# A change to a kernel

A Trainium2 kernel in raw Bass. Each change is traced through the code before it is run; then its result is given, and at the end why.

## The inputs

From the reference program:

~~~python
D_MODEL = 2048
BATCH = 1
SEQ = 256
DEPTH = 1
DEC_BATCH = 8
DEC_SEQ = 1
PAST_LEN = 2048
PAGE_SIZE = 128
D_MIX = D_MODEL
W_LRU = D_MIX // 2
W_SSD = D_MIX - W_LRU
LRU_HEADS = 16
LRU_BLOCK = W_LRU // LRU_HEADS
LRU_C = 8.0
SSD_HEAD_DIM = 64
SSD_HEADS = W_SSD // SSD_HEAD_DIM
SSD_GROUPS = 2
SSD_HPG = SSD_HEADS // SSD_GROUPS
SSD_STATE = 128
SSD_CHUNK = 128
CONV_W = 4
SSD_CONV_DIM = W_SSD + 2 * SSD_GROUPS * SSD_STATE
IN_COLS = 2 * W_LRU + W_SSD + SSD_CONV_DIM + SSD_HEADS
D_FF = 5632
N_MOD = 9
EPS = 1e-6
kernel_name = "hymba_style_rglru_ssd_macaron_decoder_step"
~~~

The reference program's inputs, by name, type and shape:

~~~text
x_prompt: float32 [1, 256, 2048]
x_sample: float32 [8, 1, 2048]
c_prompt: float32 [1, 2048]
c_sample: float32 [8, 2048]
state_lru_h: float32 [1, 8, 1024]
state_lru_conv: float32 [1, 8, 3, 1024]
state_ssm: float32 [1, 8, 16, 64, 128]
state_ssd_conv: float32 [1, 8, 3, 1536]
w_ada: float32 [1, 2048, 18432]
b_ada: float32 [1, 18432]
g_ffn1: float32 [1, 2048]
w_up1: float32 [1, 2048, 11264]
w_down1: float32 [1, 5632, 2048]
g_mix: float32 [1, 2048]
w_in: float32 [1, 2048, 4624]
lru_conv_w: float32 [1, 4, 1024]
lru_conv_b: float32 [1, 1024]
lru_wa: float32 [1, 16, 64, 64]
lru_ba: float32 [1, 1024]
lru_wi: float32 [1, 16, 64, 64]
lru_bi: float32 [1, 1024]
lru_lambda: float32 [1, 1024]
ssd_conv_w: float32 [1, 4, 1536]
ssd_conv_b: float32 [1, 1536]
ssd_dt_bias: float32 [1, 16]
ssd_A_log: float32 [1, 16]
ssd_D: float32 [1, 16]
ssd_norm_g: float32 [1, 1024]
w_out: float32 [1, 2048, 2048]
g_ffn2: float32 [1, 2048]
w_up2: float32 [1, 2048, 11264]
w_down2: float32 [1, 5632, 2048]
w_ada_f: float32 [2048, 4096]
b_ada_f: float32 [4096]
g_final: float32 [2048]
~~~

## The kernel

This version passes the check below. Parts that the changes do not touch are left out, as marked.

~~~python
from contextlib import ExitStack
import concourse.bass as bass
from concourse import mybir
F32 = mybir.dt.float32
F32R = mybir.dt.float32r
ALU = mybir.AluOpType
ACT = mybir.ActivationFunctionType
AX_X = mybir.AxisListType.X
P = 128
D = 2048
KD = D // P
NT = 256
NB = 8
COLS = NT + NB
FF = 5632
KF = FF // P
NCHUNK = 2
KC = KF // NCHUNK
UPS = KC // 2
QS = KD // 4
UNITS = QS * UPS
DNS = KD // 2
W = 1024
KW = W // P
# ... lines 25 to 31 left out
PAIR = 256
# ... lines 33 to 36 left out
SH1, SC1, G1, SH2, SC2, G2, SH3, SC3, G3, SHF, SCF = range(11)
S_FF1 = 0
S_XBC = S_FF1 + NCHUNK * (UPS + DNS)
S_DT = S_XBC + 1
S_LRU = S_XBC + KX // 4 + 1
S_Z = S_LRU + KW // 2
S_OUT = S_Z + KW // 4
S_FF2 = S_OUT + KD // 4
# ... lines 45 to 47 left out
PIECES = {
# ... lines 49 to 63 left out
def packed(blocks):
    at, copies, row = {}, [], 0
    for name, n in blocks:
        at[name] = row
        done = 0
# ... lines 69 to 77 left out
E_TILES = 4
# ... lines 79 to 87 left out
class Chain:
    def __init__(self, eng, sem):
        self.eng, self.sem, self.n = eng, sem, 0
    def add(self, ins):
        ins.then_inc(self.sem, 1)
        self.n = self.n + 1
        return self.n
    def wait(self, n=None):
        self.eng.wait_ge(self.sem, self.n if n is None else n)
    def link(self, ins):
        self.add(ins)
        self.wait()
def build(nc, ins, outs):
    with ExitStack() as ctx:
        def sb(name, shape, dt=F32):
            return ctx.enter_context(nc.sbuf_tensor(name, shape, dt))
        def sem(name):
            return ctx.enter_context(nc.semaphore(name))
        x = sb("x", [P, KD, COLS])
        h_hi = sb("h_hi", [P, KD, COLS], F32R)
        h_lo = sb("h_lo", [P, KD, COLS], F32R)
# ... lines 109 to 112 left out
        mods = sb("mods", [P, 11, KD, 9])
        gain = sb("gain", [P, KD, 9])
        ident = sb("ident", [P, P])
        tri = sb("tri", [P, P])
        ones = sb("ones", [P, P])
        cT = sb("cT", [P, KD, 32])
        eps = sb("eps", [P, 1])
        rstd = sb("rstd", [P, COLS])
        sumsq = sb("sumsq", [P, 2, COLS])
        part = sb("part", [P, 2, COLS])
        part2 = sb("part2", [P, 2, COLS])
        samp = sb("samp", [P, KD, NB])
        silu_g = sb("silu_g", [P, 2, COLS])
        ntile = sb("ntile", [P, 4, NT])
# ... lines 127 to 132 left out
        def layout(entries):
            at, made = base, []
            for name, shape, dt in entries:
# ... lines 136 to 139 left out
                at += -(-size // 32) * 32
            assert at <= base + room, (entries[0][0], at - base, room)
            return made
# ... lines 143 to 148 stand in the diff
        latebuf = mods[:, 5:11, :, :].rearrange("p a k r -> p (a k r)")[
            :, 0:(ROW_TILES - E_TILES) * P].rearrange("p (t n) -> p t n", n=P)
        _, acc_g, acc_u = layout([
# ... lines 152 to 183 left out
        b4, b5, b6, b7 = (ctx.enter_context(nc.psum_tensor(f"b{n}", [P, 512], F32))
# ... lines 185 to 190 left out
        piece_used = sem("piece_used")
        drained = [sem("drained_even"), sem("drained_odd")]
        ada_used, ada_copied = sem("ada_used"), sem("ada_copied")
        ada_turned, mod_ready = sem("ada_turned"), sem("mod_ready")
# ... lines 195 to 200 left out
        sumsq_ready, sumsq_spread, std_ready = sem("sumsq_ready"), sem("sumsq_spread"), sem("std_ready")
        aff_ready, hhi_ready, h_ready = sem("aff_ready"), sem("hhi_ready"), sem("h_ready")
# ... lines 203 to 206 left out
        mix_init, gates_zero, gates_in = sem("mix_init"), sem("gates_zero"), sem("gates_in")
# ... lines 208 to 239 left out
        def smallcol(name, n, at=0):
# ... lines 241 to 256 left out
        plan.append(("dt", S_DT, 1, 1, e + 1, o + 1, None))
        e, o = e + 2, o + 1
        for what, n, at in (("xbc", KX // 4 - 1, S_DT + 1), ("lru", S_Z - S_LRU, S_LRU),
                            ("z", S_OUT - S_Z, S_Z), ("out", S_FF2 - S_OUT, S_OUT)):
            for t in range(n):
                plan.append((what, at + t, 1, 1, e, o, t + (what == "xbc")))
# ... lines 263 to 271 stand in the diff
        products_at, vec_ends = {}, {}
        for s in sorted(per_step):
            a = len(step_of)
            products_at[s] = range(a, a + per_step[s])
            assert a // KD == (a + per_step[s] - 1) // KD
            step_of += [s] * per_step[s]
            if len(step_of) % KD == 0:
                vec_ends[s] = a // KD
# ... lines 280 to 286 stand in the diff
                return None, 3 * (QS - 1) + i
            return (q + 1, i) if i < 8 else (None, 3 * q + i - 8)
        slot_landed, stream_landed = [32] * 4, []
        for n in range(40):
            slot_landed[n % 4] += 16 if stream(n)[0] is None else 32
            stream_landed.append(slot_landed[n % 4])
# ... lines 293 to 297 left out
        N1 = QS * 5
        N2 = N1 + KD + 1
        AFF_FINAL = N2 + KW + (KD + 1) + 1
        HHI_FINAL = N2 + 2 * KW + (KD + 1)
        PIECE_KIND = {"up": "full", "down": "down", "dt": "dt", "xbc": "full", "lru": "full",
# ... lines 303 to 316 left out
        def unit_source(seg, i, k, j):
            kind, _, _, per, _, _, what = seg
            if kind == "up":
                f, c = what
                col = (c * UPS + i) * PAIR + (0 if j < 2 else FF)
                return w_up[f][:, 8 * (j % 2):8 * (j % 2) + 8, col:col + PAIR]
            if kind == "down":
                f, c = what
                k0 = c * KC + sum(PIECES["down"][:2 * j])
                nk = sum(PIECES["down"][2 * j:2 * j + 2])
# ... lines 327 to 337 stand in the diff
        def quarter_columns(q, i, v):
            return w_ada[:, 2 * i:2 * i + 2, v * D + q * 512:v * D + (q + 1) * 512]
        def quarter_slot(i):
            return (ada, first)[i // 4][:, i % 4, :].rearrange("p (v k n) -> p v k n", k=2, v=2)
        def raw_piece(m, kind):
            n, wide = PIECES[kind][m], WIDE[kind]
            first = PIECES[kind][m - 1] if m % 2 else 0
# ... lines 345 to 353 left out
        def cin_filled(idx):
            _, par, before = pair_of_conv(idx)
            return drained[par], before + 1
# ... lines 357 to 377 left out
        def _(sp):
            def ada_load(a):
                vec, k = divmod(a, KD)
                sp.wait_ge(ada_used, a - 3)
# ... lines 382 to 391 left out
            for u in range(UNITS):
# ... lines 393 to 395 left out
                if 0 <= n < 40:
                    sp.wait_ge(ada_used, n + (5 if n >= 4 else 1))
                    q, i = stream(n)
                    if q is None:
                        sp.dma_start(ada[:, n % 4, :], w_ada[:, i, G1 * D:(G1 + 1) * D]).then_inc(ada_landed[n % 4], 16)
# ... lines 401 to 411 left out
            for n, seg in enumerate(plan):
                kind, s_first, _, per, _, _, what = seg
                for i, _ in turns(seg):
                    for k in range(per):
                        s = at_step(seg, i, k)[0]
                        for j in range(4):
# ... lines 418 to 422 left out
                            if j == 2:
                                for a in loads_at.get(s, ()):
                                    if a == G3 * KD:
                                        sp.wait_ge(h_ready, 3 * KD)
# ... lines 427 to 440 left out
        def _(pool):
# ... lines 442 to 445 left out
            ch.link(pool.memset(ones[:, :], 1.0))
            pool.memset(eps[:, :], EPS)
            pool.memset(cT[:, :, :], 0.0)
# ... lines 449 to 454 stand in the diff
            pool.memset(gates_w[:, :, :, :], 0.0).then_inc(gates_zero, 1)
            def history(idx):
                name, t, kk = ("state_ssd_conv", 2 * idx, KX) if idx < 6 else \
# ... lines 458 to 514 left out
        def _(act):
            ch = Chain(act, act_chain)
            A = nc.scalar.activation
            def hi_piece(s, m, kind):
                v = s * 8 + m
                act.wait_ge((u_landed if s < UPS and m % 2 else w_landed)[m // 2], s * 16 + 16)
                if v >= 4:
                    act.wait_ge(piece_used, v - 3)
                A(split_view(w_hi, m, kind), raw_piece(m, kind), ACT.Copy).then_inc(hi_done, 1)
            def pieces_ahead(s, j, kind, nxt):
                for m in (2 * j + 3, 2 * j + 4):
                    if m == 3 and s in NORM_STEPS:
                        continue
                    if m < 8:
                        hi_piece(s, m, kind)
                    elif nxt is not None:
# ... lines 531 to 537 stand in the diff
            def quarter_hi(q, inserts):
                ks = slice(4 * q, 4 * q + 4)
                act.wait_ge(aff_ready, 5 * q + 1)
                A(h_hi[:, ks, NT:COLS], samp[:, ks, :], ACT.Copy).then_inc(hhi_ready, 1)
                for kk in range(4):
                    act.wait_ge(aff_ready, 5 * q + 2 + kk)
                    A(h_hi[:, 4 * q + kk, 0:NT], ntile[:, kk, :], ACT.Identity,
                      bias=mods[:, SH1, 4 * q + kk, 0:1]).then_inc(hhi_ready, 1)
                    for m in inserts.get(kk, ()):
                        hi_piece(0, m, "full")
            def norm_std(n, width):
# ... lines 549 to 560 stand in the diff
                act.dma_start(xrows[:, c, :], ins["x_prompt"][0, c * P:(c + 1) * P, :]).then_inc(x_rows, 16)
            row_copies(act, [c for c in ROW_COPIES if C_TILES <= c[2] < E_TILES], early_rows)
            act.wait_ge(rows_placed, 1)
            act.wait_ge(consts_ready, 1)
            A(cT[:, :, 0:9], small[:, 0:9 * KD].rearrange("p (r k) -> p k r", k=KD), ACT.Silu).then_inc(c_ready, 1)
            for b in range(KD // 2):
# ... lines 567 to 570 left out
                A((part, part2)[b % 2][:, :, :], x[:, 2 * b:2 * b + 2, :], ACT.Square).then_inc(square_made, 1)
# ... lines 572 to 574 left out
            def conv_first(idx):
                step, par, before = pair_of_conv(idx)
                r = idx % 2
                act.wait_ge(piece_used, 8 * step + (8 if par else 4))
# ... lines 579 to 584 left out
                A(windows(r)[:, :, :, CW - 1], main[:, 2 * par:2 * par + 2, NT:COLS], ACT.Copy).then_inc(drained[par], 1)
                act.wait_ge(drained[par], before + 1)
# ... lines 587 to 618 left out
            def spread_copy(n, dst):
# ... lines 620 to 622 left out
                A(dst.rearrange("p b n -> p (b n)"), b7[:, :], ACT.Copy).then_inc(spread_done, 1)
            def act_tasks(kind, t, j):
                u = 4 * t + j
                if kind == "dt" and j == 3:
# ... lines 627 to 630 left out
                    for gt, name in enumerate(("lru_wa", "lru_wi")):
                        for half in range(2):
                            o64 = 64 * half
                            act.dma_start(gates_w[o64:o64 + 64, gt, :, o64:o64 + 64],
                                          ins[name][0].rearrange("(t q) i j -> q i t j", q=2)[half]).then_inc(gates_in, 16)
                if kind == "xbc":
# ... lines 637 to 648 left out
                    if u == 9:
# ... lines 650 to 652 left out
                        A(sp4[0:NB, 0:NHEAD], dA[0:NB, 2, :], ACT.Exp).then_inc(decl_ready, 1)
                if kind in ("lru", "z"):
# ... lines 655 to 661 left out
                    if r == 2:
                        for g in range(2):
                            act.wait_ge(st_made, 1)
                            A(s0t[:, g * 512:(g + 1) * 512], (b5, b6)[g][:, :], ACT.Copy).then_inc(st_placed, 1)
                    if r == 3:
                        act.wait_ge(st_made, 2)
                        for g in range(2):
                            A(s0[:, 4 * g:4 * g + 4, :], (b5, b6)[g][:, :].rearrange("p (t n) -> p t n", n=P),
                              ACT.Copy).then_inc(st_placed, 1)
# ... lines 671 to 692 left out
                if (kind == "lru" and j == 0 and t) or (kind == "z" and u == 0):
                    q = t - 1 if kind == "lru" else 3
                    act.wait_ge(piece_used, 8 * (S_LRU + q) + 8)
                    if q:
                        act.wait_ge(out_l_ready, q)
                    A(gel[:, :, :], main[:, 2:4, 0:COLS], ACT.Gelu_apprx_tanh).then_inc(drained[1], 1)
# ... lines 699 to 706 stand in the diff
                    par = p_ % 2
                    act.wait_ge(piece_used, 8 * Z_AT[p_ // 2][0] + (8 if par else 4))
                    act.wait_ge(out_l_ready, 4)
                    if p_:
                        act.wait_ge(sz_ready, p_)
# ... lines 712 to 719 stand in the diff
                        A(h_hi[:, KW + k, :], xbc[:, k, :], ACT.Copy).then_inc(hhi_ready, 1)
                if kind == "out":
                    if u == 2:
                        act.wait_ge(out_turned, 2)
                        A(outrow[:, 0:4, :], b5[:, :].rearrange("p (a n) -> p a n", n=P), ACT.Copy)
                        A(outrow[:, 4, :], b6[:, 0:P], ACT.Copy).then_inc(out_rows_ready, 1)
                        act.wait_ge(out_rows_ready, 1)
                        for name, r, tile, at, m in OUT_COPIES:
                            dst = outs[name].rearrange({3: "a b c -> (a b c)", 4: "a b c d -> (a b c d)"}[
                                len(outs[name].shape)]).rearrange("(r p) -> r p", p=P)
                            act.dma_start(dst[r:r + m, :], outrow[at:at + m, tile, :]).then_inc(stored, 16)
# ... lines 731 to 737 left out
            for u in range(UNITS):
# ... lines 739 to 746 left out
                if q == 0:
                    act.wait_ge(piece_used, 2 * u + 1)
                    A(acc_g[:, two, :], main[:, 0:2, 0:COLS], ACT.Copy).then_inc(drained[0], 1)
                    act.wait_ge(piece_used, 2 * u + 2)
                    A(acc_u[:, two, :], main[:, 2:4, 0:COLS], ACT.Copy).then_inc(drained[1], 1)
# ... lines 752 to 759 left out
                if q == QS - 1:
                    act.wait_ge(drained[0], u + 1)
                    act.wait_ge(act_ready, pair)
                    A(silu_g[:, :, :], acc_g[:, two, :], ACT.Silu).then_inc(silu_made, 1)
            for n, seg in enumerate(plan):
                kind, s_first, count, per, _, _, what = seg
                nxt = last_kind(n)
                for i, last in turns(seg):
                    for k in range(per):
                        s, e_, o_, par = at_step(seg, i, k)
                        follows = nxt if last and k == per - 1 else PIECE_KIND[kind]
                        for j in range(4):
                            pieces_ahead(s, j, PIECE_KIND[kind], follows)
                            if kind == "up" and j == 1:
                                act.wait_ge(piece_used, s * 8 + 4)
                                act.wait_ge(drained[1], o_)
                                A(silu_g[:, :, :], main[:, 0:2, 0:COLS], ACT.Silu).then_inc(drained[0], 1)
# ... lines 777 to 800 left out
        def _(dve):
            ch = Chain(dve, dve_chain)
            TT, TS, STT = dve.tensor_tensor, dve.tensor_scalar, dve.scalar_tensor_tensor
            def lo_piece(s, m, kind):
                v = s * 8 + m
                dve.wait_ge(hi_done, v + 1)
                TT(split_view(w_lo, m, kind), raw_piece(m, kind),
                   split_view(w_hi, m, kind).bitcast(F32), ALU.subtract).then_inc(lo_done, 1)
# ... lines 809 to 818 left out
            def mod_place(vec):
                dve.wait_ge(ada_turned, vec + 3)
# ... lines 821 to 826 left out
                ins_.then_inc(mod_ready, 1)
            def quarter_place(q):
# ... lines 829 to 835 left out
                ins_.then_inc(mod_ready, 1)
            def quarter_gain(q):
                ks = slice(4 * q, 4 * q + 4)
                dve.wait_ge(mod_ready, q + 1)
# ... lines 840 to 844 left out
                TT(samp[:, ks, :], samp[:, ks, :], mods[:, SH1, ks, 1:9], ALU.add).then_inc(aff_ready, 1)
            def quarter_aff(q):
                if q:
                    dve.wait_ge(h_ready, 4 * q)
                for kk in range(4):
                    k = 4 * q + kk
                    STT(ntile[:, kk, :], x[:, k, 0:NT], gain[:, k, 0:1], rstd[:, 0:NT],
                        ALU.mult, ALU.mult).then_inc(aff_ready, 1)
            def quarter_lo(q, inserts):
                ks = slice(4 * q, 4 * q + 4)
                dve.wait_ge(hhi_ready, 5 * q + 1)
                TT(h_lo[:, ks, NT:COLS], samp[:, ks, :], h_hi[:, ks, NT:COLS].bitcast(F32), ALU.subtract)
                for kk in range(4):
                    k = 4 * q + kk
                    dve.wait_ge(hhi_ready, 5 * q + 2 + kk)
                    STT(h_lo[:, k, 0:NT], ntile[:, kk, :], mods[:, SH1, k, 0:1],
                        h_hi[:, k, 0:NT].bitcast(F32), ALU.add, ALU.subtract).then_inc(h_ready, 1)
                    for m in inserts.get(kk, ()):
                        lo_piece(0, m, "full")
            def make_gain(vec, name):
                dve.wait_ge(mod_ready, vec + 3)
                ch.link(STT(gain[:, :, :], mods[:, vec, :, :], 1.0,
                            g_of[name].unsqueeze(2).to_broadcast([P, KD, 9]), ALU.add, ALU.mult))
            def make_gate(vec, factor):
                dve.wait_ge(mod_ready, vec + 3)
                ch.link(TS(mods[:, vec, :, :], mods[:, vec, :, :], factor, None, ALU.mult))
            def norm_samples():
                ch.link(TT(samp[:, :, :], x[:, :, NT:COLS],
# ... lines 873 to 900 stand in the diff
                    xt = x[:, n0 + h:n0 + h + 1, 0:NT]
                    STT(xt, ps[:, h:h + 1, 0:NT], mods[:, vec, n0 + h:n0 + h + 1, 0:1].rearrange("p a b -> p (a b)"),
                        xt, ALU.mult, ALU.add)
                xs = x[:, n0:n0 + 2, :]
                TT(part[:, :, NT:COLS], ps[:, :, NT:COLS], mods[:, vec, n0:n0 + 2, 1:9],
# ... lines 906 to 912 stand in the diff
                bank = (b5, b6)[b % 2]
                dve.wait_ge(rows_turned, b + 1)
                if b == 0:
                    ins_ = dve.tensor_copy(small[:, 0:C_TILES * P], bank[:, 0:C_TILES * P])
                elif b == 1:
# ... lines 918 to 927 left out
            def add_square(b):
                dve.wait_ge(square_made, b + 1)
                ins_ = TT(sumsq[:, :, :], sumsq[:, :, :], (part, part2)[b % 2][:, :, :], ALU.add)
                ins_.then_inc(sumsq_ready if b == KD // 2 - 1 else square_added, 1)
# ... lines 932 to 957 left out
            def conv_tile(idx, j, marks, w):
                tap, _ = conv_params(idx, j)
                dve.wait_ge(conv0_ready, 2 * idx + j + 1)
                if w == 2:
                    ch.wait(marks[j])
                marks[j] = ch.add(STT(cfull[:, j, :], cin[:, idx % 2, j, w:w + COUT], tap(w),
                                      cfull[:, j, :], ALU.mult, ALU.add))
            def conv_last(idx, j, marks):
                tap, _ = conv_params(idx, j)
                ch.wait(marks[j])
# ... lines 968 to 1024 left out
            def sum_item(n):
                q, i = n // 4, n % 4
                g, half = q // 2, q % 2
                dve.wait_ge(st_prod, n + 1)
                dve.tensor_reduce(samp[:, 4 * g + i, 4 * half:4 * half + 4], prod[n % 2], AX_X, ALU.add).then_inc(st_sum, 1)
            def dve_tasks(kind, t, j, s, o_, e_):
# ... lines 1031 to 1113 left out
                if (kind == "lru" and t) or kind == "z":
# ... lines 1115 to 1127 left out
                    if j == 1 and (kind == "lru" or t == 0):
                        dve.wait_ge(hl_ready, q + 1)
                        dve.wait_ge(drained[1], DRAIN_GL + q + 1)
                        TT(out_l[:, 2 * q:2 * q + 2, :], gel[:, :, :], rec[:, :, :], ALU.mult).then_inc(out_l_ready, 1)
                if kind == "lru" and u or kind == "z" and u == 0:
                    sum_item(u - 1 if kind == "lru" else 15)
                if kind == "lru" and j == 3:
                    dve.wait_ge(gate_taken, 4 * (t + 1))
                    STT(th[:, 1, :, :], th[:, 1, :, :], 1.0, cval[:, :, :], ALU.add, ALU.mult).then_inc(ix_ready, 1)
                def out_l_lo(k):
# ... lines 1138 to 1144 stand in the diff
                    par = p_ % 2
                    if p_ == 0:
                        dve.wait_ge(sumsq_spread, 2)
                        ch.link(dve.memset(sumsq[:, :, :], 0.0))
                    dve.wait_ge(z_tanh, p_ + 1)
                    STT(silu_g[:, :, :], silu_g[:, :, :], 1.0, main[:, 2 * par:2 * par + 2, 0:COLS],
                        ALU.add, ALU.mult).then_inc(drained[par], 1)
                    dve.wait_ge(drained[par], Z_AT[p_ // 2][1 + par] + 1)
# ... lines 1153 to 1155 left out
                    STT(v, v, 0.5, silu_g[:, :, 0:NT], ALU.mult, ALU.mult).then_inc(sz_ready, 1)
# ... lines 1157 to 1159 left out
                if kind == "z" and u == 7:
                    dve.wait_ge(st_sum, 16)
                    ys = xbc[:, 0:KW, NT:COLS]
                    ch.link(TT(ys, ys, dfeat[:, :].unsqueeze(2).to_broadcast([P, KW, NB]), ALU.mult))
                    ch.link(TT(ys, ys, samp[:, 0:KW, :], ALU.add))
                    ch.link(STT(ys, ys, 0.5, zs[:, :, :], ALU.mult, ALU.mult))
                    ch.link(TT(samp[:, 0:KW, :], ys, ys, ALU.mult))
# ... lines 1167 to 1176 stand in the diff
                                ALU.mult, ALU.mult).then_inc(aff_ready, 1)
                        if k:
                            dve.wait_ge(hhi_ready, N2 + KW + k)
                            TT(h_lo[:, KW + k - 1, :], xbc[:, k - 1, :], h_hi[:, KW + k - 1, :].bitcast(F32),
# ... lines 1181 to 1195 stand in the diff
                for s, m, kind in unit_pieces(u):
                    lo_piece(s, m, kind)
                if q:
                    dve.wait_ge(piece_used, 2 * u + 1)
# ... lines 1200 to 1210 left out
                if q:
                    dve.wait_ge(piece_used, 2 * u + 2)
                    TT(acc_u[:, two, :], acc_u[:, two, :], main[:, 2:4, 0:COLS], ALU.add).then_inc(drained[1], 1)
                if q == QS - 1:
# ... lines 1215 to 1218 left out
                    TT(act_lo[:, two, :], part[:, :, :], act_hi[:, two, :].bitcast(F32),
                       ALU.subtract).then_inc(act_ready, 1)
            for n, seg in enumerate(plan):
                kind, s_first, count, per, _, _, what = seg
                nxt = last_kind(n)
                squares = kind == "down" and what[1] == NCHUNK - 1
                if kind == "down" and what[1] == 0:
# ... lines 1226 to 1231 stand in the diff
                    for i in range(4):
                        dve.wait_ge(st_out[i], 16 * 4)
                    dve.wait_ge(stored, 16 * (len(OUT_COPIES) + 1))
                for i, last in turns(seg):
                    for k in range(per):
                        s, e_, o_, par = at_step(seg, i, k)
                        follows = nxt if last and k == per - 1 else PIECE_KIND[kind]
                        for j in range(4):
# ... lines 1240 to 1242 left out
                            if kind == "up" and j == 3:
                                f, c = what
                                pair, done = i, i + NCHUNK * UPS * f + UPS * c
                                dve.wait_ge(piece_used, s * 8 + 8)
                                dve.wait_ge(drained[0], e_ + 1)
                                dve.wait_ge(act_ready, done)
                                TT(part[:, :, :], silu_g[:, :, :], main[:, 2:4, 0:COLS],
                                   ALU.mult).then_inc(drained[1], 1)
                                dve.wait_ge(drained[1], o_ + 1)
                                hi = act_hi[:, 2 * pair:2 * pair + 2, :]
                                ch.link(TS(hi, part[:, :, :], 1.0, None, ALU.mult))
                                TT(act_lo[:, 2 * pair:2 * pair + 2, :], part[:, :, :], hi.bitcast(F32),
# ... lines 1255 to 1271 stand in the diff
            ysamp = part[:, 0, 0:P].rearrange("p (b k) -> p k b", k=KD)
            TT(ysamp, samp[:, :, :], mods[:, SHF, :, 1:9], ALU.add).then_inc(aff_ready, 1)
            def y_odd(q):
                dve.wait_ge(y_turned, q + 1)
                dve.tensor_copy(yrows[:, :, q * PAIR:(q + 1) * PAIR],
                                main[:, q % 4, :].rearrange("p (c n) -> p c n", c=2)).then_inc(y_rows_odd, 1)
            for k in range(KD):
                if k >= 4:
                    dve.wait_ge(y_turned, (k - 4) // 2 + 1)
                STT(ntile[:, k % 4, :], x[:, k, 0:NT], gain[:, k, 0:1], rstd[:, 0:NT],
                    ALU.mult, ALU.mult).then_inc(aff_ready, 1)
# ... lines 1283 to 1286 left out
        def _(pe):
            MM = nc.tensor.matmul
            def turn(out, src):
                return nc.tensor.transpose(out, src, ident[:, :])
            def turn_part(out, src, rows=P):
                return MM(out, src, ident[0:rows, 0:rows], start=True, stop=True)
            def ada_product(a):
                vec, k = divmod(a, KD)
                pe.wait_ge(ada_landed[k % 4], slot_landed[k % 4] + 16 * ((vec - 3) * 4 + k // 4 + 1))
                if k == 0:
                    pe.wait_ge(mod_ready, vec + 2)
                for j in range(4):
                    last = MM(b4[32 * j:32 * j + 32, :], cT[:, k, :], ada[:, k % 4, j * 512:(j + 1) * 512],
                              start=k == 0, stop=k == KD - 1, tile_position=(0, 32 * j))
                last.then_inc(ada_used, 1)
            def quarter_product(q, i, slot):
                if i == 0:
                    pe.wait_ge(*((mod_ready, q) if q else (c_ready, 1)))
# ... lines 1305 to 1309 left out
                last.then_inc(ada_used, 1)
            def stream_product(n):
# ... lines 1312 to 1316 left out
                for j in range(4):
                    last = MM(b7[32 * j:32 * j + 32, :], cT[:, i, :], ada[:, n % 4, j * 512:(j + 1) * 512],
                              start=i == 0, stop=i == KD - 1, tile_position=(0, 32 * j))
                last.then_inc(ada_used, 1)
# ... lines 1321 to 1327 stand in the diff
                for c in range(2):
                    last = turn(b4[:, c * P:(c + 1) * P], ada_sum[:, c * P:(c + 1) * P])
                last.then_inc(ada_turned, 1)
            def sumsq_total(n):
# ... lines 1332 to 1345 stand in the diff
                        pe.wait_ge(h_ready, h_base + k + 1)
                    if act_base is not None and (k % 2 == 0 or kk == 0):
                        pe.wait_ge(act_ready, act_base + k // 2 + 1)
                    hi, lo = (act_hi, act_lo) if in_act else (h_hi, h_lo)
                    for half in range(wide // P):
                        cols = slice(kk * wide + half * P, kk * wide + half * P + P)
                        out = main[:, 2 * par + half, 0:COLS]
                        wh, wl = w_hi[:, m % 4, cols], w_lo[:, m % 4, cols]
                        MM(out, wh, hi[:, k, :], start=k == 0, stop=False)
                        MM(out, wh, lo[:, k, :], start=False, stop=False)
                        last = MM(out, wl, hi[:, k, :], start=False, stop=k == total - 1)
                last.then_inc(piece_used, 1)
            def rows_batch(b):
# ... lines 1359 to 1377 left out
                else:
                    pe.wait_ge(late_rows, LATE_ROWS)
                    pe.wait_ge(std_ready, 1)
                    at = E_TILES + 4 * (b - 2 - KD // 2)
# ... lines 1382 to 1400 left out
            def unit_piece(u, g):
# ... lines 1402 to 1406 left out
                for kk in range(4):
                    k = 4 * q + kk
                    if pair == 0:
                        pe.wait_ge(h_ready, k + 1)
                    for half in range(2):
# ... lines 1412 to 1415 left out
                        MM(out, wh, h_lo[:, k, :], start=False, stop=False)
                        last = MM(out, wl, h_hi[:, k, :], start=False, stop=kk == 3)
                last.then_inc(piece_used, 1)
            def prep(c):
                cs = slice(c * P, (c + 1) * P)
# ... lines 1421 to 1426 stand in the diff
                for g in range(2):
                    turn(b4[:, g * P:(g + 1) * P], xbc[:, 8 + g, cs])
                    MM(b4[:, (2 + g) * P:(3 + g) * P], xbc[:, 8 + g, cs], xbc[:, 10 + g, cs], start=True, stop=True)
                for t in range(KW):
                    last = turn((b5, b6)[t // 4][:, (t % 4) * P:(t % 4 + 1) * P], xbc[:, t, cs])
# ... lines 1432 to 1473 left out
            def col_rows(n):
                q, cc = n // 2, n % 2
                g, half = q // 2, q % 2
# ... lines 1477 to 1482 left out
                for i in range(4):
                    col = NT + 4 * half + i
# ... lines 1485 to 1487 left out
            def gates(t):
# ... lines 1489 to 1499 left out
                MM(b7[:, 0:COLS], gates_w[:, 1, t, :], cval[:, t % 2, :], start=True, stop=True).then_inc(gate_made, 1)
            def pe_tasks(kind, t, j, e_):
                u = 4 * t + j
                if kind == "xbc":
                    if u == 4:
# ... lines 1505 to 1508 left out
                        turn_part(b6[0:NB, 2 * P:3 * P], dtq[:, 2 * P:2 * P + NB]).then_inc(dt_turned, 1)
                    if u == 7:
# ... lines 1511 to 1513 left out
                        MM(b7[:, 32:64], ones[:, :], both, start=True, stop=True).then_inc(cs_spread, 1)
                    if u == 10:
                        pe.wait_ge(dexp_ready, 1)
                        MM(b6[:, 0:2 * P].rearrange("p (a n) -> p a n", a=2), ones[0:NB, :],
                           sumsq[0:NB, :, 0:P], start=True, stop=True).then_inc(samp_spread, 1)
# ... lines 1519 to 1543 left out
                if kind == "out" and u == 1:
                    pe.wait_ge(captured, 10)
                    pe.wait_ge(h_captured, 4)
                    for tile in range(OUT_TILES):
                        bank = (b5, b6)[tile // 4]
                        if tile == 4:
                            pe.wait_ge(std_ready, 3)
                        last = turn(bank[:, (tile % 4) * P:(tile % 4 + 1) * P], outcol[:, tile * P:(tile + 1) * P])
                        if tile == 3 or tile == OUT_TILES - 1:
# ... lines 1553 to 1559 stand in the diff
                unit_piece(u, 1)
                if pair == 8 and q < QS - 1:
                    quarter_turn(q + 1)
                if u == 40:
                    ada_turn(G1)
# ... lines 1565 to 1568 left out
            for n, seg in enumerate(plan):
                kind, s_first, count, per, _, _, what = seg
                pk = PIECE_KIND[kind]
                h_base, act_base = None, None
                if kind == "up" and what == (1, 0):
                    h_base = 3 * KD
                if kind == "xbc" and what == 0:
                    h_base = KD
                if kind == "out" and what == 0:
                    h_base = 2 * KD
                if kind == "down":
                    act_base = NCHUNK * UPS * what[0] + UPS * what[1]
                for i, last in turns(seg):
# ... lines 1582 to 1606 stand in the diff
                    pe.wait_ge((y_rows_even, y_rows_odd)[q % 2], (q - 4) // 2 + 1)
                for kk in range(2):
                    for c in range(2):
                        last = turn(main[:, q % 4, c * NT + kk * P:c * NT + (kk + 1) * P],
                                    ntile[:, (2 * q + kk) % 4, c * P:(c + 1) * P])
                last.then_inc(y_turned, 1)
            turn(b7[:, 0:P], part[:, 0, 0:P]).then_inc(y_turned, 1)
# ... lines 1614 to 1639 left out
~~~

## The check

Each version is built for the chip and then run in the instruction-level simulator with its race detector on. The run must end, and the outputs must be finite and agree with the reference within bounds. A version can fail by a data race, a semaphore race, a deadlock, NaN or inf, wrong values, a read of memory that it has not written, or a refusal by the build. The simulator fills memory that was never written with NaN and refuses most reads of bytes that still belong to an earlier tile. The race detector takes semaphore waits and drains, with what follows from them, as order. Queue order serves between TensorE's matmuls and transposes, except in the row-tile case below; on another engine it does not order a compute instruction's write after an earlier compute instruction's read, whatever the distance. It also counts as data races, when nothing orders them, two engines on one PSUM bank and 32-partition quadrant, reads included; two matmuls from different row tiles of one tiling mode into one bank and quadrant; and two Pool instructions in which different Q7 cores both read or both write the same 16 partitions, the cores being counted from each operand's start partition. A wait on an engine's compute instruction covers its earlier compute instructions. Most reads of SBUF or PSUM bytes last written under another tensor's name are refused, padding included.

## Change 1, to the kernel above

~~~diff
--- before.py
+++ after.py
@@ -143,6 +143,7 @@
         ada, act_hi, act_lo = layout([
             ("ada", [P, 4, D], F32), ("act_hi", [P, KC, COLS], F32R), ("act_lo", [P, KC, COLS], F32R)])
         ada_sum = outcol[:, 0:512]
+        gap_sum = silu_g.rearrange("p a n -> p (a n)")[:, 0:512]
         _, first, rowbuf = layout([
             ("ada_s", [P, 4, D], F32), ("first", [P, 4, D], F32), ("rowbuf", [P, E_TILES, P], F32)])
         xrows = raw[:, 2:4, :]
@@ -263,9 +264,10 @@
                 e, o = e + 1, o + 1
         s, e, o = ffn_plan(1, S_FF2, e, o)
         assert s == S_END
-        per_step = {}
-        for at, counts in ((UPS, (3, 3, 3, 3, 2, 2, 2, 2)), (UPS + DNS, (4,) * UPS), (2 * UPS + DNS, (2,) * DNS),
-                           (S_FF2, (2,) * 8), (S_FF2 + UPS, (2,) * DNS), (S_FF2 + UPS + DNS, (2,) * 8)):
+        GAP_STEPS = (S_XBC, S_FF2)
+        per_step = {S_XBC: 4, S_FF2: 4}
+        for at, counts in ((UPS, (3, 3, 3, 3, 2, 2, 2, 2)), (UPS + DNS, (4,) * UPS), (2 * UPS + DNS, (2,) * 6),
+                           (S_FF2 + 2, (2,) * 6), (S_FF2 + UPS, (2,) * DNS), (S_FF2 + UPS + DNS, (2,) * 8)):
             for n, count in enumerate(counts):
                 per_step[at + n] = count
         step_of = [0] * 8 + [n // 4 for n in range(40)]
@@ -280,7 +282,11 @@
         assert len(step_of) == 11 * KD
         loads_at = {}
         for a in range(3 * KD, 11 * KD):
-            loads_at.setdefault(max(step_of[a - 4] + 1, step_of[a] - 1), []).append(a)
+            if step_of[a] in GAP_STEPS:
+                at = step_of[a] - (2 if a % 4 < 2 else 1)
+            else:
+                at = max(step_of[a - 4] + 1, step_of[a] - 1)
+            loads_at.setdefault(at, []).append(a)
         def stream(n):
             q, i = divmod(n, UPS)
             if q == QS - 1:
@@ -327,11 +333,15 @@
                 return w_down[f][:, k0:k0 + nk, (i * per + k) * PAIR:(i * per + k + 1) * PAIR]
             if kind == "dt":
                 return w_in[:, 4 * j:4 * j + 4, IN_COLS - P:IN_COLS]
-            t, half = what, j // 2
+            t, half, group = what, j // 2, j % 2
+            if kind == "out" and t == 0:
+                half, group = group, half
             col = {"xbc": 3 * W + (2 * t + half) * PAIR, "z": 2 * W + (2 * t + half) * PAIR,
                    "lru": t * PAIR + (0 if half == 0 else W), "out": (2 * t + half) * PAIR}[kind]
             w = w_out if kind == "out" else w_in
-            return w[:, 8 * (j % 2):8 * (j % 2) + 8, col:col + PAIR]
+            return w[:, 8 * group:8 * group + 8, col:col + PAIR]
+        def full_place(s, m):
+            return (m // 2 % 2, 8 * (m // 4) + 4 * (m % 2)) if s == S_OUT else (m // 4, 4 * (m % 4))
         def quarter_unit(u):
             q, pair = divmod(u, UPS)
             return [w_up[0][:, 4 * q:4 * q + 4, at + pair * PAIR:at + (pair + 1) * PAIR] for at in (0, FF)]
@@ -449,6 +459,7 @@
             pool.affine_select(out=tri[:, :], in_=ones[:, :], compare_op=ALU.is_ge, fill=0.0,
                                base=0, pattern=[[1, P]], channel_multiplier=-1).then_inc(consts_ready, 1)
             pool.wait_ge(piece_used, 8 * S_XBC)
+            pool.wait_ge(ada_used, 8 * KD)
             pool.memset(outcol[:, OUT_ROWS:], 0.0)
             pool.memset(spt[:, :], 0.0)
             pool.memset(cin[:, :, :, 0:CW - 1], 0.0).then_inc(mix_init, 1)
@@ -531,7 +542,7 @@
                         hi_piece(s + 1, m - 8, nxt)
             def ada_copy(vec):
                 act.wait_ge(ada_used, vec * KD + KD)
-                A(ada_sum[:, :], (b7 if vec == G1 else b4)[:, :], ACT.Copy).then_inc(ada_copied, 1)
+                A((gap_sum if vec == SC3 else ada_sum)[:, :], (b7 if vec == G1 else b4)[:, :], ACT.Copy).then_inc(ada_copied, 1)
             def quarter_copy(q):
                 act.wait_ge(ada_used, 8 + UPS * q if q == 0 else 8 + UPS * (q - 1) + 8)
                 A(ada_sum[:, 0:PAIR], b4[:, 0:PAIR], ACT.Copy).then_inc(ada_copied, 1)
@@ -549,12 +560,13 @@
                 act.wait_ge(sumsq_spread, n)
                 A(rstd[:, :], b6[:, 0:COLS], ACT.Sqrt, bias=eps[:, 0:1], scale=1.0 / width).then_inc(std_ready, 1)
             def norm_hi(shift, a0, s, inserts):
-                act.wait_ge(aff_ready, a0 + 1)
-                A(h_hi[:, :, NT:COLS], samp[:, :, :], ACT.Copy).then_inc(hhi_ready, 1)
                 for k in range(KD):
-                    act.wait_ge(aff_ready, a0 + 2 + k)
+                    act.wait_ge(aff_ready, a0 + (2 + k if k else 1))
                     A(h_hi[:, k, 0:NT], ntile[:, k % 4, :], ACT.Identity,
                       bias=mods[:, shift, k, 0:1]).then_inc(hhi_ready, 1)
+                    if k == 0:
+                        act.wait_ge(aff_ready, a0 + 2)
+                        A(h_hi[:, :, NT:COLS], samp[:, :, :], ACT.Copy).then_inc(hhi_ready, 1)
                     if k in inserts:
                         hi_piece(s, inserts[k], "full")
             for c in range(2):
@@ -699,8 +711,9 @@
                 if kind == "lru" and j < 2:
                     spread_copy(2 * t + j, (spread_b, spread_c)[j][:, :, :])
                 if kind == "z" and u == 7:
-                    act.wait_ge(piece_used, 8 * S_OUT - 2)
-                    for k in range(4):
+                    for k in range(KW):
+                        if k % 4 == 0:
+                            act.wait_ge(piece_used, 8 * S_OUT - 3 + k // 4)
                         A(h_hi[:, k, :], out_l[:, k, :], ACT.Copy).then_inc(hhi_ready, 1)
                 if kind == "z" and u in Z_SLOTS:
                     p_ = Z_SLOTS.index(u)
@@ -712,8 +725,6 @@
                     A(silu_g[:, :, :], main[:, 2 * par:2 * par + 2, 0:COLS], ACT.Tanh, scale=0.5).then_inc(z_tanh, 1)
                 if kind == "z" and u == 7:
                     norm_std(3, W)
-                    for k in range(4, KW):
-                        A(h_hi[:, k, :], out_l[:, k, :], ACT.Copy).then_inc(hhi_ready, 1)
                     act.wait_ge(piece_used, 8 * S_OUT)
                     for k in range(KW):
                         act.wait_ge(aff_ready, N2 + k + 1)
@@ -873,28 +884,33 @@
                            rstd[:, NT:COLS].unsqueeze(1).to_broadcast([P, KD, NB]), ALU.mult))
                 ch.link(TT(samp[:, :, :], samp[:, :, :], gain[:, :, 1:9], ALU.mult))
             def norm(n, shift, a0, h0, s, inserts):
+                ch.link(TT(samp[:, :, :], x[:, :, NT:COLS], gain[:, :, 1:9], ALU.mult))
                 dve.wait_ge(std_ready, n)
                 ch.link(dve.reciprocal(rstd[:, :], rstd[:, :]))
-                norm_samples()
-                TT(samp[:, :, :], samp[:, :, :], mods[:, shift, :, 1:9], ALU.add).then_inc(aff_ready, 1)
-                def lo(k):
-                    dve.wait_ge(hhi_ready, a0 + 2 + k)
-                    STT(h_lo[:, k, 0:NT], ntile[:, k % 4, :], mods[:, shift, k, 0:1],
-                        h_hi[:, k, 0:NT].bitcast(F32), ALU.add, ALU.subtract).then_inc(h_ready, 1)
-                for k in range(KD):
+                def aff(k):
                     if k >= 4:
                         dve.wait_ge(h_ready, h0 + k - 3)
                     STT(ntile[:, k % 4, :], x[:, k, 0:NT], gain[:, k, 0:1], rstd[:, 0:NT],
                         ALU.mult, ALU.mult).then_inc(aff_ready, 1)
-                    if k == 1:
-                        dve.wait_ge(hhi_ready, a0 + 1)
-                        TT(h_lo[:, :, NT:COLS], samp[:, :, :], h_hi[:, :, NT:COLS].bitcast(F32), ALU.subtract)
-                    if k >= 1:
-                        lo(k - 1)
+                def lo(k):
+                    dve.wait_ge(hhi_ready, a0 + (2 + k if k else 1))
+                    return STT(h_lo[:, k, 0:NT], ntile[:, k % 4, :], mods[:, shift, k, 0:1],
+                               h_hi[:, k, 0:NT].bitcast(F32), ALU.add, ALU.subtract)
+                aff(0)
+                ch.link(TT(samp[:, :, :], samp[:, :, :], rstd[:, NT:COLS].unsqueeze(1).to_broadcast([P, KD, NB]), ALU.mult))
+                TT(samp[:, :, :], samp[:, :, :], mods[:, shift, :, 1:9], ALU.add).then_inc(aff_ready, 1)
+                aff(1)
+                lo(0)
+                dve.wait_ge(hhi_ready, a0 + 2)
+                TT(h_lo[:, :, NT:COLS], samp[:, :, :], h_hi[:, :, NT:COLS].bitcast(F32),
+                   ALU.subtract).then_inc(h_ready, 1)
+                for k in range(2, KD):
+                    aff(k)
+                    lo(k - 1).then_inc(h_ready, 1)
                     if k in inserts:
                         lo_piece(s, inserts[k], "full")
-                lo(KD - 1)
-            def add_branch(vec, s, par, before, n0, squares):
+                lo(KD - 1).then_inc(h_ready, 1)
+            def add_branch(vec, s, par, before, n0, squares, ends=False):
                 dve.wait_ge(piece_used, s)
                 ps = main[:, 2 * par:2 * par + 2, :]
                 for h in range(2):
@@ -906,7 +922,9 @@
                    ALU.mult).then_inc(drained[par], 1)
                 dve.wait_ge(drained[par], before + 1)
                 ch.link(TT(xs[:, :, NT:COLS], xs[:, :, NT:COLS], part[:, :, NT:COLS], ALU.add))
-                if squares:
+                if ends:
+                    TT(part2[:, :, :], xs, xs, ALU.mult).then_inc(sumsq_ready, 1)
+                elif squares:
                     ch.link(TT(part2[:, :, :], xs, xs, ALU.mult))
                     ch.link(TT(sumsq[:, :, :], sumsq[:, :, :], part2[:, :, :], ALU.add))
             def place(b):
@@ -1138,7 +1156,7 @@
                     dve.wait_ge(hhi_ready, N2 + k + 1)
                     TT(h_lo[:, k, :], out_l[:, k, :], h_hi[:, k, :].bitcast(F32), ALU.subtract).then_inc(h_ready, 1)
                 if kind == "z" and u == 7:
-                    for k in range(4):
+                    for k in range(KW):
                         out_l_lo(k)
                 if kind == "z" and u in Z_SLOTS:
                     p_ = Z_SLOTS.index(u)
@@ -1167,10 +1185,7 @@
                     dve.tensor_reduce(sumsq[:, 0, NT:COLS], samp[:, 0:KW, :].rearrange("p t b -> p b t"),
                                       AX_X, ALU.add).then_inc(sumsq_ready, 1)
                     dve.wait_ge(std_ready, 3)
-                    mark = ch.add(dve.reciprocal(rstd[:, :], rstd[:, :]))
-                    for k in range(4, KW):
-                        out_l_lo(k)
-                    ch.wait(mark)
+                    ch.link(dve.reciprocal(rstd[:, :], rstd[:, :]))
                     for k in range(KW + 1):
                         if k < KW:
                             STT(xbc[:, k, :], xbc[:, k, :], smallcol("ssd_norm_g", 1, k), rstd[:, :],
@@ -1181,15 +1196,15 @@
                                ALU.subtract).then_inc(h_ready, 1)
                     dve.wait_ge(mod_ready, G2 + 3)
                     ch.link(dve.memset(sumsq[:, :, :], 0.0))
-                if kind == "out" and j in (1, 3):
-                    par = j // 2
-                    add_branch(G2, 8 * (S_OUT + t) + (8 if par else 4), par, (e_, o_)[par], 2 * (2 * t + par), True)
+                if kind == "out" and j in ((1, 3) if t else (2, 3)):
+                    par = j // 2 if t else j - 2
+                    done = 8 * s + (8 if par else 4 if t else 6)
+                    add_branch(G2, done, par, (e_, o_)[par], 2 * (2 * t + par), True, u == 15)
+                if kind == "out" and u == 13:
+                    make_gain(SC3, "g_ffn2")
                 if kind == "out" and u == 15:
-                    dve.memset(part2[:, 0, 0:1], 0.0).then_inc(sumsq_ready, 1)
                     lo_piece(S_FF2, 2, "full")
-                    lo_piece(S_FF2, 3, "full")
-                    make_gain(SC3, "g_ffn2")
-                    norm(4, SH3, N2 + KD, 3 * KD, S_FF2, {})
+                    norm(4, SH3, N2 + KD, 3 * KD, S_FF2, {6: 3})
             for u in range(UNITS):
                 q, pair = divmod(u, UPS)
                 two = slice(2 * pair, 2 * pair + 2)
@@ -1226,6 +1241,7 @@
                     make_gate(G1 if what[0] == 0 else G3, 0.5)
                 if squares and (n == 0 or plan[n - 1][0] == "up"):
                     ch.link(dve.memset(sumsq[:, :, :], 0.0))
+                    make_gain(*((SC2, "g_mix") if what[0] == 0 else (SCF, "g_final")))
                 if kind == "down":
                     dve.wait_ge(act_ready, NCHUNK * UPS * what[0] + UPS * (what[1] + 1))
                 if kind == "up" and what == (1, 0):
@@ -1255,17 +1271,13 @@
                                    ALU.subtract).then_inc(act_ready, 1)
                             if kind == "down" and j == 3:
                                 n0 = 2 * (i * per + k)
-                                add_branch((G1, G3)[what[0]], s * 8 + 8, par, (e_, o_)[par], n0, squares)
+                                add_branch((G1, G3)[what[0]], s * 8 + 8, par, (e_, o_)[par], n0, squares, squares and n0 == KD - 2)
                             if kind not in ("up", "down"):
                                 dve_tasks(kind, what or 0, j, s, o_, e_)
                 if kind == "down" and squares and (n + 1 == len(plan) or plan[n + 1][0] != "down"):
-                    dve.memset(part2[:, 0, 0:1], 0.0).then_inc(sumsq_ready, 1)
                     if what[0] == 0:
                         lo_piece(S_XBC, 2, "full")
-                        lo_piece(S_XBC, 3, "full")
-                        make_gain(SC2, "g_mix")
-                        norm(2, SH2, N1, KD, S_XBC, {})
-            make_gain(SCF, "g_final")
+                        norm(2, SH2, N1, KD, S_XBC, {6: 3})
             dve.wait_ge(std_ready, 5)
             ch.link(dve.reciprocal(rstd[:, :], rstd[:, :]))
             norm_samples()
@@ -1321,7 +1333,8 @@
             def ada_turn(vec):
                 pe.wait_ge(ada_copied, vec + 3)
                 for q in range(4):
-                    last = turn((b7 if vec == G1 else b4)[:, q * P:(q + 1) * P], ada_sum[:, q * P:(q + 1) * P])
+                    last = turn((b7 if vec == G1 else b4)[:, q * P:(q + 1) * P],
+                                (gap_sum if vec == SC3 else ada_sum)[:, q * P:(q + 1) * P])
                 last.then_inc(ada_turned, 1)
             def quarter_turn(q):
                 pe.wait_ge(ada_copied, q + 1)
@@ -1332,14 +1345,23 @@
                 pe.wait_ge(sumsq_ready, n)
                 MM(b6[:, 0:COLS], ones[:, :], sumsq[:, 0, :], start=True, stop=False)
                 MM(b6[:, 0:COLS], ones[:, :], sumsq[:, 1, :], start=False, stop=True).then_inc(sumsq_spread, 1)
-            def piece(s, m, kind, par, h_base=None, act_base=None, before=None, in_act=False):
+            def sums_and_products(n, step):
+                gap = products_at.get(step, ())
+                MM(b6[:, 0:COLS], ones[:, :], sumsq[:, 0, :], start=True, stop=False)
+                MM(b6[:, 0:COLS], ones[:, :], sumsq[:, 1, :], start=False, stop=False)
+                for a in gap[:1]:
+                    ada_product(a)
+                pe.wait_ge(sumsq_ready, n)
+                MM(b6[:, 0:COLS], ones[:, :], part2[:, 0, :], start=False, stop=False)
+                MM(b6[:, 0:COLS], ones[:, :], part2[:, 1, :], start=False, stop=True).then_inc(sumsq_spread, 1)
+                for a in gap[1:]:
+                    ada_product(a)
+            def piece(s, m, kind, par, at, h_base=None, act_base=None, before=None, in_act=False):
                 pe.wait_ge(lo_done, s * 8 + (m + 1))
                 if before:
                     pe.wait_ge(drained[par], before)
                 wide = WIDE[kind]
-                group = PIECES[kind] if kind != "full" else PIECES[kind][4 * (m // 4):4 * (m // 4) + 4]
-                at = sum(group[:m % 4 if kind == "full" else m])
-                total = sum(group)
+                total = KD if kind == "full" else sum(PIECES[kind])
                 for kk in range(PIECES[kind][m]):
                     k = at + kk
                     if h_base is not None:
@@ -1421,6 +1443,7 @@
                 if c == 0:
                     pe.wait_ge(xbc_ready, 6)
                     pe.wait_ge(samp_placed, 1)
+                    pe.wait_ge(mod_ready, SC3 + 3)
                 else:
                     pe.wait_ge(y_placed, 8)
                     pe.wait_ge(gate_taken, 12)
@@ -1553,7 +1576,7 @@
                             last.then_inc(out_turned, 1)
                 if kind == "out" and u == 15:
                     pe.wait_ge(out_rows_ready, 1)
-                    sumsq_total(4)
+                    sums_and_products(4, S_FF2)
             for u in range(UNITS):
                 q, pair = divmod(u, UPS)
                 unit_piece(u, 0)
@@ -1582,25 +1605,25 @@
                     for k in range(per):
                         s, e_, o_, par = at_step(seg, i, k)
                         for j in range(4):
-                            if j == 0:
+                            if j == 0 and s not in GAP_STEPS:
                                 for a in products_at.get(s, ()):
                                     ada_product(a)
                             for m in (2 * j, 2 * j + 1):
-                                if kind == "out" and what == 0 and m == 1:
+                                if s == S_OUT and m == 2:
                                     pe.wait_ge(y_placed, 16)
                                     sumsq_total(3)
                                 if pk == "full":
-                                    par_m, first = m // 4, m % 4 == 0
+                                    par_m, at = full_place(s, m)
                                 else:
-                                    par_m, first = par, m == 0
-                                piece(s, m, pk, par_m, h_base if m < 4 else None,
-                                      act_base, (e_, o_)[par_m] if first else None, kind == "down")
+                                    par_m, at = par, sum(PIECES[pk][:m])
+                                piece(s, m, pk, par_m, at, None if pk == "full" and par_m else h_base,
+                                      act_base, (e_, o_)[par_m] if at == 0 else None, kind == "down")
                             if j == 2 and s in vec_ends:
                                 ada_turn(vec_ends[s])
                             if kind not in ("up", "down"):
                                 pe_tasks(kind, what or 0, j, e_)
                 if kind == "down" and what[1] == NCHUNK - 1 and (n + 1 == len(plan) or plan[n + 1][0] != "down"):
-                    sumsq_total(2 if what[0] == 0 else 5)
+                    sums_and_products(*((2, S_XBC) if what[0] == 0 else (5, None)))
             for q in range(KW):
                 pe.wait_ge(hhi_ready, HHI_FINAL + 2 * q + 2)
                 if q >= 4:
~~~

### Trace

1. Hunks in order.
- 143: `gap_sum`, a 512-column view of `silu_g` ([P, 2, 264], 528 columns).
- 263/280: products per step move; two gap steps S_XBC and S_FF2 with 4 each; `loads_at`.
- 327: S_OUT weight order, `full_place`.
- 449: Pool waits `ada_used` 128.
- 531/1321: SC3 copy and turn use `gap_sum`.
- 549/873: the norm is reordered (`aff_ready`, `hhi_ready`, `h_ready`).
- 699/712/1138/1167: all eight `out_l` tiles go into `h_hi`/`h_lo` before `norm_std(3)`.
- 906/1255: `ends` makes `part2` raise `sumsq_ready`.
- 1181/1226: `make_gain` earlier, `{6: 3}`.
- 1332/1553/1582: `sums_and_products`, `piece(..., at)`, sumsq_total(3) at m == 2.
- 1421: `prep(0)` waits `mod_ready` 10.

2. Product schedule. UPS=11, DNS=8, S_XBC=38, S_LRU=42, S_Z=46, S_OUT=48, S_FF2=52. Start a=48. Steps 11..18 take 20 (a to 68), 19..29 take 44 (to 112), 30..35 take 12 (to 124), step 38 takes 124..127. Step 52 takes 128..131, 54..59 reach 144, 63..70 reach 160, 71..78 reach 176 = 11*KD. No step straddles a multiple of 16, so both asserts hold. SC3 (vec 7) now ends at step 38.

3. Loads. a=124,125 go to step 36 and 126,127 to 37; `sp.wait_ge(ada_used, a - 3)` for 125 needs product 121 (step 34), for 127 product 123 (step 35). For step 52: 128,129 at step 50, 130,131 at 51; a=132 at max(53, 53). Each slot's loads stay in ascending order, so `ada_landed` counts hold. Could `sp.wait_ge(h_ready, 3 * KD)` at step 50 deadlock? `h_ready` 48 comes from the z u == 7 block, which needs sumsq_total(3), which needs only the first two S_OUT pieces. Their weights were queued at step 48. Closed.

4. `ada` versus the mixer's buffers. Products 124..127 now run after `piece_used` 304, the old gate for Pool's memsets. `pool.wait_ge(ada_used, 8 * KD)` orders them behind the products. Conv writes wait `8 * step + 4` or more, and PE issues the products before any S_XBC piece. `outcol` is no longer SC3's staging.

5. `gap_sum`. Written by ACT after `ada_used` 128. The last `silu_g` reader is DVE's `TT(part, silu_g, main...)` in step 29; the down pieces wait `act_ready`, raised later by DVE, so PE's product increment follows that read. PE reads it in `ada_turn` at step 38, j == 2. The next printed writer is the Gelu into `gel`, which is `silu_g`, waiting a `piece_used` PE raises afterwards. All 512 columns are written first, under the same tensor. The lines placing `ada_copy`, and some xbc tasks, are left out. The reuse of b4 in `prep(0)` is covered by `mod_ready` SC3+3.

6. First product of G3, a=128: k == 0 waits `mod_ready` 10, which is SC3's place. b4 is overwritten before `sumsq_ready` 4 is waited on, but after `ada_landed` (hence `h_ready` 48) and `y_placed` 16. No printed late reader of b4 remains.

7. `sums_and_products` reads `sumsq` before `pe.wait_ge(sumsq_ready, n)`. Is the last accumulation ordered? At n=2 the last `sumsq` update is step 36's add_branch, linked by `ch.link`. PE has since waited `lo_done` 37*8+8. The hi counterpart issues m=3..7 of a step inside that step; DVE's matching lines are left out, but on that schedule lo pieces m=3..7 of step 37 follow step 36's linked update. At n=4 the last update is u == 13 (j == 1), and m=7 goes at j == 2, after it. The final pair travels in `part2` with `sumsq_ready`, after the x sample update was linked. Ordered on that schedule.

8. The b6 group stays open while a product goes to b4. The Trainium skill's PSUM page limits the `first_mm` clear to the bank, so b6 keeps its sum. `out_rows_ready` still precedes the n=4 writes; for n=5 the Sqrt reader of b6 is behind norm 4's `h_ready`. `products_at.get(None, ())` is empty.
`part2` is rewritten only after a `std_ready` wait. The old `sumsq` clears remain: `sumsq_spread` 2 for z, the linked one at z's end.

9. Norm counts with base a0. `aff(0)` gives a0+1, samples a0+2, `aff(1)` a0+3, `aff(15)` a0+17. ACT waits a0+1, a0+2, then a0+2+k. `hhi_ready` follows the same order: lo(0) waits a0+1, the sample TT a0+2, lo(15) a0+17.
`h_ready`: the TT gives h0+1 and covers lo(0) before it; lo(1)..lo(15) give 15 more, 16 in all. PE's k=0 wait h0+1 therefore covers both. `aff(4)` waits h0+1, covering lo(0)'s read of ntile slot 0; `aff(15)` waits h0+12, lo(11). Reads of fresh `ntile` and `samp` pass through ACT's waits.

10. The early `samp = x*gain` before `std_ready`: x samples are linked by add_branch, gain by make_gain. Earlier `samp` readers: before norm 2, quarter readers lie behind `h_ready` and PE's pieces; before norm 4 the reduce lies behind `std_ready` 3. Gain overwrites: SC2 at step 30 (mod_ready 7, ended step 21), SCF at step 82 (ended step 78), SC3 at u == 13. Earlier gain readers were linked, or raised `aff_ready`, answered by `hhi_ready` waits on DVE.

11. `{6: 3}`: the old code made lo piece 3 before the norm, so its hi piece already cannot depend on `norm_hi`'s affine tiles; delaying the lo closes no cycle. `lo_done` order stays 2, then 3. DVE's norm waits on ACT only, never on PE's pieces.

12. S_OUT order. `full_place`: m=0..7 gives (0,0),(0,4),(1,0),(1,4),(0,8),(0,12),(1,8),(1,12). `unit_source` j=1 gives half 1, group 0, matching m=2,3; j=2 gives half 0, group 1. start at k=0, stop at k=15, separate `main` rows. `drained` waits fall on m=0 and m=2. par 1 has no h_base, but m=0,1 already waited for k 0..7 and m=4,5 for 8..15.
add_branch for t=0: par 0 waits 8*s+6 (m=5) at j == 2, par 1 waits 8*s+8 at j == 3. Both agree. Other out steps keep +4/+8.

13. `out_l` copies: `8 * S_OUT - 3 + k // 4` is 381 for k 0..3 and 382 for 4..7. Step 47's m=4 is the last reader of k 0..3 and m=5 of 4..7, so both are exact. `out_l` itself: `act.wait_ge(out_l_ready, 4)` ran at an earlier Z slot, since four distinct slots cannot all be u 7. DVE's lows wait N2+k+1.
Cycle test: PE's m=0,1 need `h_ready` 33..40, made before `norm_std(3)`; sumsq_total(3) then precedes m=2. S_OUT's lo pieces 0..2 go out before the z block on the hi schedule. No cycle.

14. Weighing. No fault was met. The riskiest new access is the unwaited `sumsq` read in `sums_and_products`, closed by the last step's `lo_done` waits; next is `gap_sum`, resting partly on unprinted xbc lines. The forecast is a pass.

Verdict before the run: it passes the check (chance of passing: 82 in 100).

### Result

The version passed the check. It also gave the right result on a Trainium2 chip.

## Why change 1 passed

A near version failed with a data race:

~~~text
RaceCondition: Single-core race (core 0)
READ(ada_49) without proper synchronization with prior op WRITE(cin_63) which is Pool instruction #14, but this READ is only synchronized with Pool instructions through #11.
Prior Instruction I-1276 :  PL Memset out=[dt.float32@cin_63_set:[[1164, 128], [291, 4], [1, 3]]] mode=Const constant=0  update:S[mix_init]++1
Current Instruction I-15734 :  PE Matmult out=[dt.float32@b4_set+32768:[[512, 32], [1, 512]]] in=[dt.float32@ada_49_set+5120:[[8192, 128], [1, 512]], dt.float32@cT_set+448:[[512, 128], [1, 32]]] start_tensor_calc=False stop_tensor_calc=False tile_size=(128, 32) tile_position=(0, 64) 
~~~

From that version to this one:

~~~diff
--- before.py
+++ after.py
@@ -460,4 +460,5 @@
                                base=0, pattern=[[1, P]], channel_multiplier=-1).then_inc(consts_ready, 1)
             pool.wait_ge(piece_used, 8 * S_XBC)
+            pool.wait_ge(ada_used, 8 * KD)
             pool.memset(outcol[:, OUT_ROWS:], 0.0)
             pool.memset(spt[:, :], 0.0)
~~~

The place most easily broken is the `ada` space that the mixer's buffers reuse. The change puts four products, a = 124 to 127, at S_XBC: `per_step = {S_XBC: 4, S_FF2: 4}`. The existing Pool gate, `pool.wait_ge(piece_used, 8 * S_XBC)`, covers only pieces of the steps before S_XBC. PE issues the moved products after those pieces, so that gate no longer covers their reads of `ada`.

The added `pool.wait_ge(ada_used, 8 * KD)` waits for 128. `ada_product` raises `ada_used` once per product, on its last matmul, so 128 is reached when a = 127 has finished reading. Pool's memsets follow.

The near version lacks just that line. Its message names a PE Matmult reading `ada_49` into `b4` against the Pool Memset of `cin_63` that raises `mix_init`: `pool.memset(cin[:, :, :, 0:CW - 1], 0.0)`. The read's offset 5120 is 2 * 2048 + 2 * 512, so slot 2 and j = 2, which tile_position (0, 64) agrees with. The `cT` offset 448 is 14 * 32, so k = 14; of the four moved products that is a = 126. Nothing ordered the two.

The rule is the check's, as the message applies it: a read and a write of the same bytes on two engines need a wait between them.

The trace in hindsight. Step 4 decided it: it named the moved products, the old gate of 304 and the added wait, which is the pair in the near version's message. Step 14 nevertheless ranked the unwaited `sumsq` read as riskiest and did not list this place.



Steps 5 and 7 rested on left-out lines: where `ada_copy` and some xbc tasks stand, and when DVE issues its lo pieces. Step 13 used that same unseen lo schedule. The pass shows that no race or deadlock was reported there in the simulator, and the chip run gave the right result. It does not show those steps' reasons.

To carry over. When reads of a buffer move to a later step, recheck every gate that lets another engine write buffers sharing its bytes: a count that covered the old last read may stop short of the new one.
